# A change to a kernel

A Trainium2 kernel in raw Bass. Each change is traced through the code before it is run; then its result is given, and at the end why.

## The inputs

From the reference program:

~~~python
D_MODEL = 1024
BATCH = 1
SEQ = 512
DEPTH = 1
DEC_BATCH = 8
DEC_SEQ = 16
PAST_LEN = 128
CHUNK = 64
D_CONV = D_MODEL
CONV_W = 3
RET_HEADS = 4
RET_DK = D_MODEL // RET_HEADS
RET_DV = D_MODEL // RET_HEADS
D_RET_V = RET_HEADS * RET_DV
D_MIX = D_MODEL
ROPE_BASE = 10000.0
PEER_HEADS = 8
N_KEYS = 128
N_EXPERTS = N_KEYS * N_KEYS
PEER_TOPK = 16
D_KEY = 256
D_HALF = D_KEY // 2
PEER_BLOCK = 128
EPS = 1e-6
IN_SPLITS = (D_CONV, D_CONV, D_CONV, RET_HEADS * RET_DK, RET_HEADS * RET_DK, D_RET_V, D_RET_V, D_MIX, D_MIX)
D_IN = 3 * D_CONV + 2 * RET_HEADS * RET_DK + 2 * D_RET_V + 2 * D_MIX
kernel_name = 'hybrid_conv_retention_peer_stream_step'
_drawn_inputs = setup_inputs
def setup_inputs(seed: int = 0) -> dict:
    key = jax.random.key(seed)
    ks = jax.random.split(key, 15)
    nrm = jax.random.normal
    f32 = jnp.float32
    return {
        'x_prompt': nrm(ks[0], (BATCH, SEQ, D_MODEL), f32),
        'x_sample': nrm(ks[1], (DEC_BATCH, DEC_SEQ, D_MODEL), f32),
        'state_conv': nrm(ks[2], (DEPTH, DEC_BATCH, CONV_W - 1, D_CONV), f32),
        'state_ret': nrm(ks[3], (DEPTH, DEC_BATCH, RET_HEADS, RET_DK, RET_DV), f32) * RET_DK ** -0.5,
        'norm1_g': 1.0 + 0.02 * nrm(ks[4], (DEPTH, D_MODEL), f32),
        'w_in': nrm(ks[5], (DEPTH, D_MODEL, D_IN), f32) * D_MODEL ** -0.5,
        'conv_w': nrm(ks[6], (DEPTH, CONV_W, D_CONV), f32) * CONV_W ** -0.5,
        'w_out': nrm(ks[7], (DEPTH, D_MIX, D_MODEL), f32) * D_MIX ** -0.5,
        'norm2_g': 1.0 + 0.02 * nrm(ks[8], (DEPTH, D_MODEL), f32),
        'peer_wq': nrm(ks[9], (DEPTH, D_MODEL, PEER_HEADS * D_KEY), f32) * D_MODEL ** -0.5,
        'peer_subkeys': nrm(ks[10], (DEPTH, 2, N_KEYS, D_HALF), f32) * D_HALF ** -0.5,
        'peer_u': nrm(ks[11], (DEPTH, N_EXPERTS, D_MODEL), f32) * D_MODEL ** -0.5,
        'peer_v': nrm(ks[12], (DEPTH, N_EXPERTS, D_MODEL), f32) * PEER_HEADS ** -0.5,
        'final_g': 1.0 + 0.02 * nrm(ks[13], (D_MODEL,), f32),
    }
def setup_inputs(seed=0):
    import zlib
    import numpy as np
    out = dict(_drawn_inputs(seed))
    spreads = {}
    factors = {}
    for name, (base, spread) in spreads.items():
        noise = np.random.default_rng([zlib.crc32(name.encode()), seed]).standard_normal(out[name].shape)
        drawn = base * np.exp(spread * noise) if base else spread * noise
        out[name] = __import__('jax').numpy.asarray(drawn.astype(out[name].dtype))
    for name, factor in factors.items():
        out[name] = (out[name] * factor).astype(out[name].dtype)
    return out
~~~

## The kernel

This version passes the check below. Parts that the changes do not touch are left out, as marked.

~~~python
from contextlib import ExitStack
import numpy as np
import concourse.bass as bass
from concourse import mybir
from concourse.alu_op_type import AluOpType as ALU
F32 = mybir.dt.float32
F32R = mybir.dt.float32r
BF16 = mybir.dt.bfloat16
U32 = mybir.dt.uint32
ACT = mybir.ActivationFunctionType
AX = mybir.AxisListType
ds = bass.ds
P = 128
D = 1024
KT = D // P
PROMPT, STREAMS, STEP = 512, 8, 16
T = PROMPT + STREAMS * STEP
TT = T // P
PT = PROMPT // P
HALF = T // 2
PAST = 128
CONV_W = 3
HEADS, DK, DV = 4, 256, 256
PH, NKEY, TOPK = 8, 128, 16
SIDES = 2 * PH
KW = 6
GROUP = 4
NE_GROUPS = NKEY // GROUP
EPS = 1e-6
SPLITS = {n: i * KT for i, n in enumerate(("cb", "cc", "ch", "q", "k", "v", "rg", "ga", "gb"))}
A_MIX = 9 * KT
N_WOUT = KT
A_WQ = SIDES
# ... lines 34 to 36 left out
GT = 64
LOWEST = -3.0e38
ROUND = 2 * GROUP
FILL = 3
EARLY = 2 * TT * ROUND // GROUP + FILL
# ... lines 42 to 52 left out
    half = DK // 2
# ... lines 54 to 58 left out
    scale = DK ** -0.5
# ... lines 60 to 71 left out
    g16 = np.broadcast_to(np.exp(lg * STEP)[None, :], (P, HEADS))
# ... lines 73 to 81 left out
        self.eng, self.sem, self.base, self.n = eng, sem, 0, 0
# ... lines 83 to 91 left out
    def then(self, ins):
        self.mark(ins)
        self.eng.wait_ge(self.sem, self.base + self.n)
def build_program(nc, io):
    ctx = ExitStack()
    with ctx:
# ... lines 98 to 101 left out
        def take(cursor, shape, dt):
            n = int(np.prod(shape[1:])) * (2 if dt == BF16 else 4)
            n = (n + 31) // 32 * 32
            t = at(cursor[0], shape, dt)
            cursor[0] += n
            assert cursor[0] <= nc.sbuf_usable_end, cursor[0]
            return t
        def sem(name):
            return ctx.enter_context(nc.semaphore(name))
        base = [(nc.sbuf_base + 63) // 64 * 64]
        h_hi = take(base, [P, KT, T], F32R)
        h_lo = take(base, [P, KT, T], F32R)
# ... lines 114 to 117 left out
        ident = take(base, [P, P], F32)
        ones = take(base, [P, P], F32)
        g1 = take(base, [P, KT], F32)
        g2 = take(base, [P, KT], F32)
        ss = take(base, [P, TT], F32)
        rms = take(base, [P, TT], F32)
        rstd = take(base, [P, TT], F32)
        vs = take(base, [P, TT], F32)
        eps = take(base, [P, 1], F32)
        nothing = take(base, [P, 1], F32)
        after = base[0]
# ... lines 129 to 135 left out
        cos = take(r, [P, T], F32)
        sin = take(r, [P, T], F32)
# ... lines 138 to 141 left out
        g16 = take(r, [P, HEADS], F32)
# ... lines 143 to 152 left out
        xs = at(conv_from, [P, 2, D], F32)
        hf = at(conv_from + 8192, [P, 2, 512], F32)
        c = [after]
        m_hi = take(c, [P, KT, T], F32R)
        m_lo = take(c, [P, KT, T], F32R)
        newc = take(c, [P, KT, 2 + 2 * STREAMS], F32)
        c_in = take(c, [P, 4, T], F32)
# ... lines 160 to 162 left out
        convw = take(c, [P, KT, CONV_W], F32)
        sconv = take(c, [P, KT, 2 * STREAMS], F32)
        top = nc.sbuf_usable_end // 64 * 64
        wb = [top - 8 * D * 4]
# ... lines 167 to 178 left out
        qpT = take(k, [P, SIDES, T], F32)
        skT = take(k, [P, 2, NKEY], F32)
        q_cur = take(k, [P, SIDES, P], F32)
# ... lines 182 to 196 left out
        xs2 = at(after + 2 * KT * T * 4 + 1024, [P, 2, D], F32)
        hf2 = at(after + 2 * KT * T * 4 + 1024 + 8192, [P, 2, 512], F32)
# ... lines 199 to 202 left out
        gts = [take(o, [P, NKEY, GT], F32) for _ in range(2)]
        assert max(k[0], o[0]) <= top - 2 * T * 4
        e = [after]
        p_hi, p_lo = [], []
        for _ in range(2):
            p_hi.append(take(e, [P, GROUP, T], F32R))
            p_lo.append(take(e, [P, GROUP, T], F32R))
        al = take(e, [P, GROUP, T], F32)
        gr = take(e, [P, GROUP, T], F32)
        p32 = take(e, [P, T], F32)
        assert e[0] <= top - 8 * D * 4
        fin_g = at(after, [P, D], F32)
        fin_y = at(after + D * 4, [P, 2, D], F32)
        ps = ctx.enter_context(nc.psum_tensor("ps", [P, 8, 512], F32))
        gates = nc.dram_tensor("gates", [P, NKEY, T], F32).ap()
        acts = nc.dram_tensor("acts", [EARLY * GROUP, P, T], F32).ap()
        loaded = [sem(f"raw_loaded{u}") for u in range(GROUP)]
        hi_ready = sem("hi_ready")
        lo_ready = sem("lo_ready")
        a_used = sem("a_used")
        evac = sem("evac")
        consts = sem("norm_consts_loaded")
        ret_consts = sem("retention_consts_loaded")
        conv_consts = sem("conv_consts_loaded")
        peer_consts = sem("retrieval_consts_loaded")
        x_loaded = [sem(f"x_loaded{i}") for i in range(TT)]
# ... lines 229 to 236 stand in the diff
        qk_ready = sem("qk_ready")
        kvT_done = sem("kvT_done")
        kv_ready = sem("kv_ready")
# ... lines 240 to 246 left out
        sp_stored = sem("prompt_state_stored")
        st_stored = [sem(f"stream_state_stored{i}") for i in range(STREAMS)]
# ... lines 249 to 256 left out
        gate_used = sem("gate_used")
        c_used = sem("c_used")
        m_ready = sem("m_ready")
# ... lines 260 to 265 left out
        qcur_ready = sem("qcur_ready")
# ... lines 267 to 269 left out
        pickT_used = sem("pickT_used")
        iota_ready = sem("iota_ready")
        onehot_ready = sem("onehot_ready")
        onehot_used = sem("onehot_used")
        gt_ready = sem("gt_ready")
        gt_stored = [sem(f"gt_stored{i}") for i in range(2)]
        g_loaded = [sem(f"g_loaded{u}") for u in range(GROUP)]
        a_loaded = [sem(f"a_loaded{u}") for u in range(GROUP)]
        a_stored = [sem(f"a_stored{i}") for i in range(2)]
        p_mult = sem("p_mult")
        p_ready = sem("p_ready")
        y_ready = sem("y_ready")
        y_stored = [sem(f"y_stored{i}") for i in range(2)]
        fin_loaded = sem("fin_loaded")
        N_W0 = A_MIX
        N_WQ = N_W0 + N_WOUT
        N_U = N_WQ + A_WQ
        N_V = N_U + EARLY * GROUP
        N_C = N_V + EARLY * GROUP
        A_U = A_MIX + A_WQ
# ... lines 290 to 293 left out
        def _(sp):
            def tile_in(u, src, turn_, first=False):
                if not first:
                    sp.wait_ge(lo_ready, turn_ * GROUP + (u + 1 - GROUP))
                sp.dma_start(raw[:, u, :], src).then_inc(loaded[u], 16)
            def tile_of(t, i):
# ... lines 300 to 311 stand in the diff
                tile_in(u, io["w_in"][GROUP + u, :, :], 1)
            def state_of(name, h, s):
                return io[name][ds(h, 1), :, s, :, :].rearrange("o p a b -> (o p) a b")
            def states_out(g, which):
                for s in which:
                    sp.wait_ge(st_ready, g * (1 + STREAMS) + (s + 1))
                    if s == 0:
                        sp.dma_start(io["sp_out"][ds(g, 1), :, :, :].rearrange("o p a b -> (o p) (a b)"),
                                     sp_new[:, :]).then_inc(sp_stored, 16)
# ... lines 321 to 356 left out
            def acts_out(g, u):
                sp.wait_ge(evac, g * GROUP + (A_U + u + 1))
                sp.dma_start(tile_of(acts, g * GROUP + u), spill[:, u % 2, :]).then_inc(a_stored[u % 2], 16)
            with sp.Fori(0, EARLY - 1) as g:
# ... lines 361 to 369 stand in the diff
                src = gates[:, ds(g * GROUP + u, 1), :].rearrange("p o t -> p (o t)")
                sp.dma_start(gr[:, u, :], src).then_inc(g_loaded[u], 16)
                if early:
# ... lines 373 to 381 stand in the diff
                for u in range(GROUP):
                    pair_in(g, u)
                    tile_in(u, tile_of(io["peer_v"], g * GROUP + (u + GROUP)), g + (N_V // GROUP + 1))
# ... lines 385 to 390 left out
            with sp.Fori(EARLY + 1, NE_GROUPS - 1) as g:
                r_ = g * 2 + (N_C // GROUP - 2 * EARLY)
                for u in range(GROUP):
                    pair_in(g, u, early=False)
                    tile_in(u, tile_of(io["peer_v"], g * GROUP + (u - GROUP)), r_)
# ... lines 396 to 398 left out
            r_ = g * 2 + N_C // GROUP - 2 * EARLY
            for u in range(GROUP):
                pair_in(g, u, early=False)
                tile_in(u, io["peer_v"][(g - 1) * GROUP + u, :, :], r_)
            for u in range(GROUP):
                tile_in(u, io["peer_v"][g * GROUP + u, :, :], r_ + 1)
            sp.wait_ge(acc_added, 10 * NE_GROUPS)
            sp.dma_start(fin_g[:, :], io["final_g"]).then_inc(fin_loaded, 16)
            for tt in range(TT):
                sp.wait_ge(y_ready, tt + 1)
                sp.dma_start(io["y"][tt * P:(tt + 1) * P, :], fin_y[:, tt % 2, :]).then_inc(y_stored[tt % 2], 16)
            sp.wait_ge(y_stored[0], 16 * ((TT + 1) // 2))
            sp.wait_ge(y_stored[1], 16 * (TT // 2))
        @block.gpsimd
        def _(pool):
            def low(dst, u, n):
                pool.wait_ge(hi_ready, n + 1)
# ... lines 416 to 433 stand in the diff
                for u in range(GROUP):
                    low(B, u, i * (2 * GROUP) + (N_V + u))
# ... lines 436 to 451 left out
        def _(act):
            def high_a(u, n, a, ring_free=True):
                act.wait_ge(loaded[u], (n - u) * (16 // GROUP) + 16)
                if ring_free:
                    act.wait_ge(a_used, a - 3)
                nc.scalar.activation(wa_hi[u][:, :], raw[:, u, :], ACT.Copy).then_inc(hi_ready, 1)
            def high_b(u, n):
                act.wait_ge(loaded[u], (n - u) * (16 // GROUP) + 16)
                nc.scalar.activation(wb_hi[u][:, :], raw[:, u, :], ACT.Copy).then_inc(hi_ready, 1)
# ... lines 461 to 464 left out
            def out_of_psum(dst, par, func, a):
                act.wait_ge(a_used, a + 1)
                nc.scalar.activation(two(dst), tile_psum(par), func).then_inc(evac, 1)
            def norm_row(which, tt):
                n = which * TT + tt
                nc.scalar.activation(ps[:, 2:4, :].rearrange("p a b -> p (a b)"), x[:, tt, :], ACT.Square,
                                     accum_out=ss[:, tt:tt + 1]).then_inc(sum_done, 1)
# ... lines 472 to 481 stand in the diff
                if t in (1, 2):
                    for tt in range(4) if t == 1 else [4]:
                        act.wait_ge(kvT_done, g * TT + (tt + 1))
                        nc.scalar.activation(kv[:, tt, :], ps[:, 4 + tt % 4, :], ACT.Copy).then_inc(kv_ready, 1)
                if t == 4:
                    for et in range(2):
                        act.wait_ge(o_done, g * 2 + (et + 1))
                        nc.scalar.activation(o_sb[:, et, 0:PROMPT], ps[:, 6 - 2 * et, :], ACT.Copy).then_inc(o_ready, 1)
# ... lines 490 to 535 left out
                for t in range(8):
                    head_tile(h, t)
            for t in range(8):
                gb_tile(t)
            retention_end(HEADS - 1)
# ... lines 541 to 573 stand in the diff
                    a = i * GROUP + (A_MIX + u)
                    high_a((u + 2) % GROUP, i * GROUP + (N_WQ + u + 2), a + 2, not (first and u < 2))
                    if first and u == 0:
                        act.wait_ge(h_ready, 4 * TT)
                        act.dma_start(skT[:, :, :].rearrange("p a b -> p (a b)"), io["skT"]).then_inc(peer_consts, 16)
                        act.dma_start(iota16[:, :], io["iota16"]).then_inc(peer_consts, 16)
                    dst = qpT[:, ds(i * GROUP + u, 1), :].rearrange("p o t -> p (o t)")
                    out_of_psum(dst, u % 2, ACT.Copy, a)
            wq_tiles(0, True)
            with act.Fori(1, A_WQ // GROUP) as i:
                wq_tiles(i, False)
            def early_tile(j, t, first=False):
                a = j + (A_U + t)
                act.wait_ge(a_used, a + 1)
                if not (first and t < 2):
                    act.wait_ge(a_stored[t % 2], j * 8 + 16 * (t // 2))
                nc.scalar.activation(two(spill[:, t % 2, :]), tile_psum(t % 2), ACT.Gelu).then_inc(evac, 1)
            def next_high(j, t):
                high_a((t + 2) % GROUP, j + (N_U + t + 2), j + (A_U + t + 2))
            def queries(tt):
                nc.scalar.activation(q_cur[:, :, :], qpT[:, :, ds(tt * P, P)], ACT.Copy).then_inc(qcur_ready, 1)
            act.wait_ge(evac, A_U)
            queries(0)
            def retrieval_round(tt, first, last):
                j = tt * ROUND
                for t in range(ROUND):
                    next_high(j, t)
                    early_tile(j, t, first)
# ... lines 602 to 612 left out
            def gate_round(i, first):
                j = i * ROUND + TT * ROUND
                for t in range(ROUND):
                    half = t // GROUP
                    next_high(j, t)
                    early_tile(j, t)
                    if t % GROUP == 0:
                        if first:
                            act.wait_ge(pickT_used, 3 * TT)
                        else:
                            act.wait_ge(gt_stored[half], i * 16)
                    for n in range(4 * t, 4 * t + 4):
                        act.wait_ge(onehot_used, i * (4 * ROUND) + (n + 1))
                        src = ps[:, 4 + n % 4, :].rearrange("p (k t) -> p k t", t=4)
                        at_ = (n % (2 * ROUND)) * 4
                        nc.scalar.activation(gts[half][:, :, at_:at_ + 4], src, ACT.Copy).then_inc(gt_ready, 1)
                    if t % GROUP == GROUP - 1:
                        act.wait_ge(gt_ready, i * (4 * ROUND) + 4 * (t + 1))
                        act.dma_start(gates[:, :, ds(i * (2 * GT) + half * GT, GT)],
                                      gts[half][:, :, :]).then_inc(gt_stored[half], 16)
            gate_round(0, True)
            with act.Fori(1, TT) as i:
                gate_round(i, False)
            with act.Fori(EARLY - FILL, EARLY - 1) as g:
                for t in range(GROUP):
# ... lines 638 to 695 left out
        def _(dve):
            line = Line(dve, dve_chain)
            def then(ins, s, value):
# ... lines 699 to 735 stand in the diff
                a, b = qk_raw[:, src, :], qk_raw[:, src + 1, :]
                line.then(nc.vector.tensor_tensor(dst[:, 0, :], a, cos[:, :], ALU.mult))
# ... lines 738 to 783 left out
            def outputs(g):
                dve.wait_ge(orms_ready, g + 1)
                r_, v_ = sq[1], sq[0]
# ... lines 787 to 793 left out
                for et in range(2):
                    yr = yret[:, ds(g * 2 + et, 1), :].rearrange("p o t -> p (o t)")
                    line.then(nc.vector.tensor_tensor(o_sb[:, et, :], o_sb[:, et, :], r_, ALU.mult))
                    then(nc.vector.tensor_tensor(yr, yr, o_sb[:, et, :], ALU.mult), yret_ready, g * 2 + (et + 1))
            def gb_times(t):
# ... lines 799 to 805 stand in the diff
                g = h - 1
                scores(g)
# ... lines 808 to 842 left out
            with dve.Fori(0, KT) as ct:
# ... lines 844 to 852 left out
                line.then(nc.vector.scalar_tensor_tensor(cv[:, 0:CW], ub[:, 2:2 + CW], w[2], cv[:, 0:CW], ALU.mult, ALU.add))
                nr = newc[:, ds(ct, 1), :].rearrange("p o t -> p (o t)")
# ... lines 855 to 863 stand in the diff
                mh = m_hi[:, ds(ct, 1), :].rearrange("p o t -> p (o t)")
                ml = m_lo[:, ds(ct, 1), :].rearrange("p o t -> p (o t)")
                line.then(nc.vector.tensor_scalar(mh, y[:, :], 1.0, None, ALU.mult))
                nc.vector.tensor_tensor(ml, y[:, :], mh.bitcast(F32), ALU.subtract).then_inc(m_ready, 1)
                dve.wait_ge(m_ready, ct + 1)
            line.close(KT)
            def add_products(stage, odd, between=()):
                between = list(between)
                for n in range(10):
                    tt, dh = n // 2, n % 2
                    dve.wait_ge(acc_done, stage * 10 + (n + 1))
                    sl = x[:, tt, dh * 512:(dh + 1) * 512]
                    nc.vector.tensor_tensor(sl, sl, ps[:, acc_bank(n, odd), :], ALU.add).then_inc(acc_added, 1)
# ... lines 877 to 890 stand in the diff
            def settle():
                line.mark(nc.vector.memset(nothing[:, 0:1], 0.0))
            def top_sixteen(rows, less, values, places):
                every = list(enumerate(zip(rows, less)))
                settle()
                for s, (row, _) in every:
                    last = nc.vector.max(values[:, s, 0:8], row)
                line.then(last)
                settle()
                for s, (row, low) in every:
                    last = nc.vector.match_replace(low, values[:, s, 0:8], row, LOWEST)
                line.then(last)
                settle()
                for s, (row, low) in every:
                    nc.vector.max(values[:, s, 8:16], low)
                    last = nc.vector.max_index(places[:, s, 0:8], values[:, s, 0:8], row)
# ... lines 907 to 987 left out
            def weigh(g, par, early):
                def step(u):
                    if early:
                        dve.wait_ge(a_loaded[u], g * 16 + 16)
                    else:
                        dve.wait_ge(evac, g * GROUP + (A_U + u + 1))
                    dve.wait_ge(g_loaded[u], g * 16 + 16)
                    then(nc.vector.tensor_tensor(p32[:, :], al[:, u, :], gr[:, u, :], ALU.mult), p_mult,
                         g * GROUP + (u + 1))
                    line.then(nc.vector.tensor_copy(p_hi[par][:, u, :], p32[:, :]))
                    nc.vector.tensor_tensor(p_lo[par][:, u, :], p32[:, :], p_hi[par][:, u, :].bitcast(F32),
                                            ALU.subtract).then_inc(p_ready, 1)
                    dve.wait_ge(p_ready, g * GROUP + (u + 1))
# ... lines 1001 to 1023 left out
            def final_rows(tt):
                if tt >= 1:
# ... lines 1026 to 1030 left out
                    nc.vector.scalar_tensor_tensor(fin_y[:, (tt - 1) % 2, :], x[:, tt - 1, :], rstd[:, tt - 1:tt],
                                                   fin_g[:, :], ALU.mult, ALU.mult).then_inc(y_ready, 1)
            add_products(NE_GROUPS, 0, [lambda tt=tt: final_rows(tt) for tt in range(TT)])
# ... lines 1034 to 1053 stand in the diff
                    if not (first and n < 4):
                        pe.wait_ge(acc_added, stage * 10 + (n - 3))
                    out = ps[:, acc_bank(n, odd), :]
                    tok = slice(tt * P, (tt + 1) * P)
# ... lines 1058 to 1063 stand in the diff
                    last.then_inc(acc_done, 1)
                    if n % 2 and n < 2 * len(between):
                        between[n // 2]()
            def turn_rows(which, tt, xs_):
# ... lines 1068 to 1084 stand in the diff
                last.then_inc(kvT_done, 1)
            def score(j):
                n, bank, q0 = att_n[j], [5, 6, 7, 4, 5][j], j * P
                for d in range(2):
                    last = nc.tensor.matmul(ps[:, bank, 0:n], kT[:, d, q0:q0 + P], qT[:, d, q0:q0 + n],
                                            start=(d == 0), stop=(d == 1))
                last.then_inc(att_done, 1)
            def stream(g, s):
                pe.wait_ge(s_loaded[s], g * 16 + 16)
                for et in range(2):
                    for d in range(2):
                        last = nc.tensor.matmul(
# ... lines 1097 to 1107 left out
            def retention_step(g, t, first=False):
# ... lines 1109 to 1150 left out
                if t == 7:
                    pe.wait_ge(sq_ready, g * 2 + 2)
                    for hv in range(2):
                        for et in range(2):
                            last = nc.tensor.matmul(ps[:, 5 + 2 * hv, 0:HALF], ones[:, :],
# ... lines 1156 to 1169 left out
            with pe.Fori((HEADS * 8 + KT) // GROUP, A_MIX // GROUP) as i:
                for u in range(GROUP):
                    product(u, u % 2, i * GROUP + u, i * GROUP + u)
# ... lines 1173 to 1204 stand in the diff
                    last = nc.tensor.transpose(ps[:, 4, i * P:(i + 1) * P], pick[:, i, :], ident[:, :])
                last.then_inc(pickT_done, 1)
            retrieval_round(0, True)
            with pe.Fori(1, TT) as tt:
                retrieval_round(tt, False)
            def gate_round(i, first):
                for t in range(ROUND):
                    early_up(i * ROUND + TT * ROUND, t)
                    for par in range(2):
                        blk = 2 * t + par
                        pe.wait_ge(onehot_ready, i * (6 * ROUND) + 3 * (blk + 1))
                        for q in range(2):
# ... lines 1217 to 1220 left out
                            for w in range(4):
                                b = q * 4 + w
                                for part in range(3):
                                    last = nc.tensor.matmul(bank[:, :, w], eq2[:, par, :, b], ew[:, par, part, :, b],
                                                            start=(part == 0), stop=(part == 2))
                            last.then_inc(onehot_used, 1)
            pe.wait_ge(pickT_used, TT * 3)
            gate_round(0, True)
            with pe.Fori(1, TT) as i:
                gate_round(i, False)
            with pe.Fori(EARLY - FILL, EARLY) as g:
                for t in range(GROUP):
# ... lines 1233 to 1241 stand in the diff
            with pe.Fori(0, (EARLY - 1) // 2) as i:
                down(i * 2, 0, i * (2 * GROUP) + (N_V + GROUP - 1), wb)
                down(i * 2 + 1, 1, i * (2 * GROUP) + (N_V + 2 * GROUP - 1), wa)
# ... lines 1245 to 1285 left out
    io, named = {}, {}
    for name, a in arrays.items():
        named["in_" + name] = a
        io[name] = nc.dram_tensor("in_" + name, a.shape, mybir.dt.from_np(a.dtype), kind="ExternalInput").ap()
    for name, shape in OUTS.items():
        io[name] = nc.dram_tensor("out_" + name, shape, F32, kind="ExternalOutput").ap()
# ... lines 1292 to 1295 left out
    sp = got["out_sp_out"].transpose(0, 2, 1, 3).reshape(1, 1, HEADS, DK, DV)
# ... lines 1297 to 1299 left out
~~~

## The check

Each version is built for the chip and then run in the instruction-level simulator with its race detector on. The run must end, and the outputs must be finite and agree with the reference within bounds. A version can fail by a data race, a semaphore race, a deadlock, NaN or inf, wrong values, a read of memory that it has not written, or a refusal by the build. The simulator fills memory that was never written with NaN and refuses most reads of bytes that still belong to an earlier tile. The race detector takes semaphore waits and drains, with what follows from them, as order. Queue order serves between TensorE's matmuls and transposes, except in the row-tile case below; on another engine it does not order a compute instruction's write after an earlier compute instruction's read, whatever the distance. It also counts as data races, when nothing orders them, two engines on one PSUM bank and 32-partition quadrant, reads included; two matmuls from different row tiles of one tiling mode into one bank and quadrant; and two Pool instructions in which different Q7 cores both read or both write the same 16 partitions, the cores being counted from each operand's start partition. A wait on an engine's compute instruction covers its earlier compute instructions. Most reads of SBUF or PSUM bytes last written under another tensor's name are refused, padding included.

## Change 1, to the kernel above

~~~diff
--- before.py
+++ after.py
@@ -229,8 +229,10 @@
         rms_ready = sem("rms_ready")
         sum_done = sem("sum_done")
         tabs_loaded = sem("decays_loaded")
+        factor_ready = sem("factor_ready")
         xs_ready = sem("xs_ready")
         xsT_done = sem("xsT_done")
+        h_split = sem("h_split")
         h_ready = sem("h_ready")
         eps_ready = sem("eps_ready")
         dve_chain = sem("dve_chain")
@@ -300,12 +302,9 @@
                 return t[ds(i, 1), :, :].rearrange("o p f -> (o p) f")
             for tt in range(TT):
                 sp.dma_start(x[:, tt, :], io["x"][tt * P:(tt + 1) * P, :]).then_inc(x_loaded[tt], 16)
-            small = [(ident, "ident"), (ones, "ones"), (g1, "norm1_g"), (g2, "norm2_g")]
-            for t, n in small:
-                sp.dma_start(t[:, :], io[n]).then_inc(consts, 16)
             for u in range(GROUP):
                 tile_in(u, io["w_in"][u, :, :], 0, first=True)
-            for t, n in ((cos, "cos"), (sin, "sin"), (g16, "g16")):
+            for t, n in ((cos, "cos"), (sin, "sin"), (g16, "g16"), (ones, "ones"), (g2, "norm2_g")):
                 sp.dma_start(t[:, :], io[n]).then_inc(ret_consts, 16)
             sp.dma_start(kcol[:, :, :].rearrange("p a b -> p (a b)"), io["kcol"]).then_inc(ret_consts, 16)
             for u in range(GROUP):
@@ -361,9 +360,6 @@
                 for u in range(GROUP):
                     tile_in(u, tile_of(io["u_t"], g * GROUP + (u + GROUP)), g + (N_U // GROUP + 1))
                     acts_out(g, u)
-            for u in range(GROUP):
-                tile_in(u, io["peer_v"][u, :, :], N_V // GROUP)
-                acts_out(EARLY - 1, u)
             def pair_in(g, u, first=False, early=True):
                 if not first:
                     sp.wait_ge(p_mult, g * GROUP + (u + 1 - GROUP))
@@ -373,9 +369,13 @@
                     sp.dma_start(al[:, u, :], tile_of(acts, g * GROUP + u)).then_inc(a_loaded[u], 16)
             for i in range(2):
                 sp.wait_ge(gt_stored[i], 16 * (T // GT // 2))
+                sp.wait_ge(a_stored[i], 16 * ((EARLY - 2) * GROUP // 2))
+            for u in range(GROUP):
+                pair_in(0, u, first=True)
+                tile_in(u, io["peer_v"][u, :, :], N_V // GROUP)
+                acts_out(EARLY - 1, u)
+            for i in range(2):
                 sp.wait_ge(a_stored[i], 16 * (EARLY * GROUP // 2))
-            for u in range(GROUP):
-                pair_in(0, u, first=True)
             for u in range(GROUP):
                 tile_in(u, io["peer_v"][GROUP + u, :, :], N_V // GROUP + 1)
             with sp.Fori(1, EARLY - 1) as g:
@@ -416,18 +416,36 @@
                 hi, lo = dst
                 nc.gpsimd.tensor_tensor(lo[u][:, :], raw[:, u, :], hi[u][:, :].bitcast(F32),
                                         ALU.subtract).then_inc(lo_ready, 1)
+            def rows_low(which, tt, hf_):
+                for b in range(2):
+                    pool.wait_ge(h_split, which * 2 * TT + 2 * tt + b + 1)
+                    f = hf_[:, b, :].rearrange("p (k t) -> p k t", k=4)
+                    hs = (slice(None), slice(4 * b, 4 * b + 4), slice(tt * P, (tt + 1) * P))
+                    nc.gpsimd.tensor_tensor(h_lo[hs], f, h_hi[hs].bitcast(F32), ALU.subtract).then_inc(h_ready, 1)
             A, B = (wa_hi, wa_lo), (wb_hi, wb_lo)
-            with pool.Fori(0, A_MIX // GROUP) as i:
+            for tt in range(TT - 1):
+                rows_low(0, tt, hf)
+            low(A, 0, 0)
+            rows_low(0, TT - 1, hf)
+            for u in range(1, GROUP):
+                low(A, u, u)
+            with pool.Fori(1, A_MIX // GROUP) as i:
                 for u in range(GROUP):
                     low(A, u, i * GROUP + u)
             for u in range(GROUP):
                 low(B, u, N_W0 + u)
             for u in range(GROUP):
                 low(A, u, N_W0 + GROUP + u)
+            for tt in range(TT - 1):
+                rows_low(1, tt, hf2)
+            low(A, 0, N_WQ)
+            rows_low(1, TT - 1, hf2)
+            for u in range(1, GROUP):
+                low(A, u, N_WQ + u)
             pool.wait_ge(acc_added, 10)
             nc.gpsimd.iota(iotaK[:, :, :], [[1, NKEY], [0, BLK]], base=0, channel_multiplier=0,
                            allow_small_or_imprecise_dtypes=True).then_inc(iota_ready, 1)
-            with pool.Fori(0, A_WQ // GROUP + EARLY) as i:
+            with pool.Fori(1, A_WQ // GROUP + EARLY) as i:
                 for u in range(GROUP):
                     low(A, u, i * GROUP + (N_WQ + u))
             with pool.Fori(0, (EARLY - 1) // 2) as i:
@@ -472,10 +490,21 @@
                 act.wait_ge(sum_done, n + 1)
                 nc.scalar.activation(rms[:, tt:tt + 1], ss[:, tt:tt + 1], ACT.Sqrt, bias=eps[:, 0:1],
                                      scale=1.0 / D).then_inc(rms_ready, 1)
+            def scale_rows(which, tt, xs_):
+                act.wait_ge(factor_ready, which * TT + tt + 1)
+                if tt >= 2:
+                    act.wait_ge(xsT_done, which * 2 * TT + 2 * (tt - 1))
+                nc.scalar.activation(xs_[:, tt % 2, :], x[:, tt, :], ACT.Copy,
+                                     scale=rstd[:, tt:tt + 1]).then_inc(xs_ready, 1)
+            act.dma_start(ident[:, :], io["ident"]).then_inc(consts, 16)
+            act.dma_start(g1[:, :], io["norm1_g"]).then_inc(consts, 16)
             act.wait_ge(eps_ready, 1)
             for tt in range(TT):
                 act.wait_ge(x_loaded[tt], 16)
                 norm_row(0, tt)
+                if tt:
+                    scale_rows(0, tt - 1, xs)
+            scale_rows(0, TT - 1, xs)
             high_a(0, 0, 0, False)
             high_a(1, 1, 1, False)
             def retention_step(g, t):
@@ -541,33 +570,44 @@
             act.wait_ge(gate_used, KT)
             act.dma_start(convw[:, :, :].rearrange("p a b -> p (a b)"), io["conv_w"]).then_inc(conv_consts, 16)
             act.dma_start(sconv[:, :, :].rearrange("p a b -> p (a b)"), io["state_conv"]).then_inc(conv_consts, 16)
-            def conv_tiles(ct, first, last):
+            def conv_tile(ct, u, first=False):
+                if u == 0 and not first:
+                    act.wait_ge(c_used, ct)
+                out_of_psum(c_in[:, u, :], u % 2, ACT.Sigmoid if u == 3 else ACT.Copy, ct * GROUP + (HEADS * 8 + KT + u))
+            def conv_tiles(ct, first=False):
                 for u in range(GROUP):
                     a = ct * GROUP + (HEADS * 8 + KT + u)
-                    if not (last and u >= 2):
-                        high_a((u + 2) % GROUP, a + 2, a + 2)
-                    else:
-                        if u == 2:
-                            for s in [sp_stored] + st_stored:
-                                act.wait_ge(s, 16 * HEADS)
-                        high_b(2 * u - 4, N_W0 + 2 * u - 4)
-                        high_b(2 * u - 3, N_W0 + 2 * u - 3)
-                    if u == 0 and not first:
-                        act.wait_ge(c_used, ct)
-                    out_of_psum(c_in[:, u, :], u % 2, ACT.Sigmoid if u == 3 else ACT.Copy, a)
-            conv_tiles(0, True, False)
+                    high_a((u + 2) % GROUP, a + 2, a + 2)
+                    conv_tile(ct, u, first)
+            conv_tiles(0, first=True)
             with act.Fori(1, KT - 1) as ct:
-                conv_tiles(ct, False, False)
-            conv_tiles(KT - 1, False, True)
-            for u in range(GROUP):
+                conv_tiles(ct)
+            high_a(2, A_MIX - 2, A_MIX - 2)
+            conv_tile(KT - 1, 0)
+            high_a(3, A_MIX - 1, A_MIX - 1)
+            for s in [sp_stored] + st_stored:
+                act.wait_ge(s, 16 * HEADS)
+            high_b(0, N_W0)
+            conv_tile(KT - 1, 1)
+            high_b(1, N_W0 + 1)
+            high_b(2, N_W0 + 2)
+            conv_tile(KT - 1, 2)
+            high_b(3, N_W0 + 3)
+            for u in range(2):
+                high_a(u, N_W0 + GROUP + u, A_MIX + u)
+            conv_tile(KT - 1, 3)
+            for u in range(2, GROUP):
                 high_a(u, N_W0 + GROUP + u, A_MIX + u)
             act.wait_ge(newc_ready, KT)
             act.dma_start(io["newc"], newc[:, :, :].rearrange("p a b -> p (a b)")).then_inc(out_stored, 16)
             for tt in range(TT):
                 act.wait_ge(acc_added, 2 * (tt + 1))
                 norm_row(1, tt)
+                if tt < TT - 1:
+                    scale_rows(1, tt, xs2)
             act.wait_ge(out_stored, 16)
             high_a(0, N_WQ, 0, False)
+            scale_rows(1, TT - 1, xs2)
             high_a(1, N_WQ + 1, 0, False)
             def wq_tiles(i, first):
                 for u in range(GROUP):
@@ -699,37 +739,30 @@
                 ins.then_inc(s, 1)
                 dve.wait_ge(s, value)
             nc.vector.memset(eps[:, :], EPS).then_inc(eps_ready, 1)
-            def newton(r_, t_, mean_, scale, shift):
-                line.then(nc.vector.tensor_tensor(t_, r_, r_, ALU.mult))
-                line.then(nc.vector.tensor_scalar(vs[:, 0:1], mean_, scale, shift, ALU.mult, ALU.add))
-                line.then(nc.vector.tensor_tensor(t_, t_, vs[:, 0:1], ALU.mult))
-                line.then(nc.vector.tensor_scalar(t_, t_, -0.5, 1.5, ALU.mult, ALU.add))
-                line.then(nc.vector.tensor_tensor(r_, r_, t_, ALU.mult))
             def row_factor(which, tt):
                 dve.wait_ge(rms_ready, which * TT + tt + 1)
-                c_ = slice(tt, tt + 1)
-                line.then(nc.vector.reciprocal(rstd[:, c_], rms[:, c_]))
-                newton(rstd[:, c_], rms[:, c_], ss[:, c_], 1.0 / D, EPS)
-            def normed(which, tt, xs_):
-                row_factor(which, tt)
-                if tt >= 2:
-                    dve.wait_ge(xsT_done, which * 2 * TT + 2 * (tt - 1))
-                nc.vector.tensor_scalar(xs_[:, tt % 2, :], x[:, tt, :], rstd[:, tt:tt + 1], None,
-                                        ALU.mult).then_inc(xs_ready, 1)
+                r_, t_, m_ = (t[:, tt:tt + 1] for t in (rstd, rms, ss))
+                line.then(nc.vector.reciprocal(r_, t_))
+                line.then(nc.vector.tensor_tensor(t_, r_, r_, ALU.mult))
+                line.then(nc.vector.tensor_scalar(m_, m_, 1.0 / D, EPS, ALU.mult, ALU.add))
+                line.then(nc.vector.tensor_tensor(t_, t_, m_, ALU.mult))
+                line.then(nc.vector.tensor_scalar(t_, t_, -0.5, 1.5, ALU.mult, ALU.add))
+                then(nc.vector.tensor_tensor(r_, r_, t_, ALU.mult), factor_ready, which * TT + tt + 1)
             def split_rows(which, tt, hf_, gain):
                 for b in range(2):
                     dve.wait_ge(xsT_done, which * 2 * TT + 2 * tt + b + 1)
+                    if tt:
+                        dve.wait_ge(h_ready, which * 2 * TT + 2 * (tt - 1) + b + 1)
                     gb = gain[:, 4 * b:4 * b + 4].unsqueeze(2).broadcast_to([P, 4, P])
                     src = ps[:, b, :].rearrange("p (k t) -> p k t", k=4)
                     f = hf_[:, b, :].rearrange("p (k t) -> p k t", k=4)
                     hs = (slice(None), slice(4 * b, 4 * b + 4), slice(tt * P, (tt + 1) * P))
                     line.then(nc.vector.tensor_tensor(f, src, gb, ALU.mult))
-                    line.then(nc.vector.tensor_copy(h_hi[hs], f))
-                    nc.vector.tensor_tensor(h_lo[hs], f, h_hi[hs].bitcast(F32), ALU.subtract).then_inc(h_ready, 1)
-            dve.wait_ge(consts, 16 * 4)
+                    nc.vector.tensor_copy(h_hi[hs], f).then_inc(h_split, 1)
+            dve.wait_ge(consts, 16 * 2)
             for tt in range(TT + 1):
                 if tt < TT:
-                    normed(0, tt, xs)
+                    row_factor(0, tt)
                 if tt:
                     split_rows(0, tt - 1, hf, g1)
             def rotate(h, src, dst, n):
@@ -799,7 +832,7 @@
                 dve.wait_ge(evac, HEADS * 8 + t + 1)
                 nc.vector.tensor_tensor(yret[:, t, :], yret[:, t, :], qk_raw[:, t % GROUP, :],
                                         ALU.mult).then_inc(gate_used, 1)
-            dve.wait_ge(ret_consts, 16 * 4)
+            dve.wait_ge(ret_consts, 16 * 6)
             rotate_q(0)
             rotate_k(0)
             def head_round(h, first):
@@ -855,9 +888,10 @@
                 line.then(nc.vector.tensor_copy(nr[:, 0:2], ub[:, PROMPT:PROMPT + 2]))
                 nc.vector.tensor_copy(nr[:, 2:].rearrange("p (b s) -> p b s", b=STREAMS), uv[:, :, STEP:]).then_inc(newc_ready, 1)
                 dve.wait_ge(newc_ready, ct + 1)
-                dve.wait_ge(evac, ct * 4 + (HEADS * 8 + KT + 4))
+                dve.wait_ge(evac, ct * 4 + (HEADS * 8 + KT + 3))
                 line.then(nc.vector.tensor_tensor(y[:, 0:PROMPT], cv[:, 0:PROMPT], cb[:, 0:PROMPT], ALU.mult))
                 line.then(nc.vector.tensor_tensor(streams_of(y[:, PROMPT:T]), cvs, streams_of(cb[:, PROMPT:T]), ALU.mult))
+                dve.wait_ge(evac, ct * 4 + (HEADS * 8 + KT + 4))
                 line.then(nc.vector.tensor_tensor(y[:, :], y[:, :], ga, ALU.mult))
                 nc.vector.tensor_tensor(y[:, :], y[:, :], yret[:, ds(ct, 1), :].rearrange("p o t -> p (o t)"), ALU.add).then_inc(c_used, 1)
                 dve.wait_ge(c_used, ct + 1)
@@ -877,14 +911,12 @@
                     if n % 2 and n < 2 * len(between):
                         between[n // 2]()
             def norm_step(tt):
-                if 1 <= tt <= TT:
-                    normed(1, tt - 1, xs2)
-                if tt >= 3:
-                    split_rows(1, tt - 3, hf2, g2)
+                if tt < TT:
+                    row_factor(1, tt)
+                if tt:
+                    split_rows(1, tt - 1, hf2, g2)
             add_products(0, 0, [lambda tt=tt: norm_step(tt) for tt in range(TT)])
             norm_step(TT)
-            norm_step(TT + 1)
-            norm_step(TT + 2)
             dve.wait_ge(peer_consts, 16 * 2)
             dve.wait_ge(h_ready, 4 * TT)
             K_PER = 8 + 1 + 8 + 1 + 3 + 6 + 2 + 1 + 3
@@ -1034,20 +1066,22 @@
             final_rows(TT)
         @block.tensor
         def _(pe):
-            def product(u, par, n, a, wait_evac=True):
+            def product(u, par, n, a, wait_evac=True, rows_from=None):
                 pe.wait_ge(lo_ready, n + 1)
                 if wait_evac:
                     pe.wait_ge(evac, a - 1)
                 for hv in range(2):
                     out = ps[:, 2 * par + hv, 0:HALF]
                     tok = slice(hv * HALF, (hv + 1) * HALF)
+                    if rows_from is not None:
+                        pe.wait_ge(h_ready, rows_from + 2 * -(-(hv + 1) * HALF // P))
                     for k in range(KT):
                         cols = slice(k * P, (k + 1) * P)
                         nc.tensor.matmul(out, wa_hi[u][:, cols], h_hi[:, k, tok], start=(k == 0), stop=False)
                         nc.tensor.matmul(out, wa_hi[u][:, cols], h_lo[:, k, tok], start=False, stop=False)
                         last = nc.tensor.matmul(out, wa_lo[u][:, cols], h_hi[:, k, tok], start=False, stop=(k == KT - 1))
                 last.then_inc(a_used, 1)
-            def by_token(lhs, rhs, stage, odd, first=False, between=()):
+            def by_token(lhs, rhs, stage, odd, ready, first=False, between=()):
                 between = list(between)
                 for n in range(10):
                     tt, dh = n // 2, n % 2
@@ -1058,6 +1092,8 @@
                     cols = slice(dh * 512, (dh + 1) * 512)
                     for i, ((lh, ll), (rh, rl)) in enumerate(zip(lhs, rhs)):
                         e_ = i == len(lhs) - 1
+                        if n == 0:
+                            ready(i)
                         nc.tensor.matmul(out, lh[:, tok], rh[:, cols], start=(i == 0), stop=False)
                         nc.tensor.matmul(out, ll[:, tok], rh[:, cols], start=False, stop=False)
                         last = nc.tensor.matmul(out, lh[:, tok], rl[:, cols], start=False, stop=e_)
@@ -1068,17 +1104,16 @@
                 pe.wait_ge(xs_ready, which * TT + tt + 1)
                 for b in range(2):
                     if tt:
-                        pe.wait_ge(h_ready, which * 2 * TT + 2 * (tt - 1) + b + 1)
+                        pe.wait_ge(h_split, which * 2 * TT + 2 * (tt - 1) + b + 1)
                     for k in range(4):
                         cols = slice((4 * b + k) * P, (4 * b + k + 1) * P)
                         last = nc.tensor.transpose(ps[:, b, k * P:(k + 1) * P], xs_[:, tt % 2, cols], ident[:, :])
                     last.then_inc(xsT_done, 1)
-            pe.wait_ge(consts, 16 * 4)
+            pe.wait_ge(consts, 16 * 2)
             for tt in range(TT):
                 turn_rows(0, tt, xs)
-            pe.wait_ge(h_ready, 2 * TT)
             def head_tile(h, t, first=False):
-                product(t % GROUP, t % 2, h * 8 + t, h * 8 + t, not (first and t < 2))
+                product(t % GROUP, t % 2, h * 8 + t, h * 8 + t, not (first and t < 2), 0 if first and t == 0 else None)
             def turn_kv(tt):
                 for i, src in enumerate((kT[:, 0, :], kT[:, 1, :], vT[:, 0, :], vT[:, 1, :])):
                     last = nc.tensor.transpose(ps[:, 4 + tt % 4, i * P:(i + 1) * P], src[:, tt * P:(tt + 1) * P], ident[:, :])
@@ -1173,32 +1208,35 @@
             wb = [(wb_hi[u][:, :], wb_lo[u][:, :]) for u in range(GROUP)]
             wa = [(wa_hi[u][:, :], wa_lo[u][:, :]) for u in range(GROUP)]
             def norm_step(tt):
-                if tt >= 2:
-                    turn_rows(1, tt - 2, xs2)
-            pe.wait_ge(m_ready, KT)
-            pe.wait_ge(lo_ready, N_W0 + N_WOUT)
+                if tt:
+                    turn_rows(1, tt - 1, xs2)
+            def w_out_ready(i):
+                pe.wait_ge(lo_ready, N_W0 + i + 1)
+                pe.wait_ge(m_ready, i + 1)
             pe.wait_ge(evac, A_MIX)
             pe.wait_ge(yret_ready, 2 * HEADS)
-            by_token([(m_hi[:, kk, :], m_lo[:, kk, :]) for kk in range(KT)], wb + wa, 0, 0, first=True,
+            by_token([(m_hi[:, kk, :], m_lo[:, kk, :]) for kk in range(KT)], wb + wa, 0, 0, w_out_ready, first=True,
                      between=[lambda tt=tt: norm_step(tt) for tt in range(TT)])
             norm_step(TT)
-            norm_step(TT + 1)
-            pe.wait_ge(h_ready, 4 * TT)
-            with pe.Fori(0, A_WQ // GROUP) as i:
+            for u in range(GROUP):
+                product(u, u % 2, N_WQ + u, A_MIX + u, rows_from=2 * TT if u == 0 else None)
+            with pe.Fori(1, A_WQ // GROUP) as i:
                 for u in range(GROUP):
                     product(u, u % 2, i * GROUP + (N_WQ + u), i * GROUP + (A_MIX + u))
             pe.wait_ge(peer_consts, 16 * 2)
             def early_up(j, t):
                 product(t % GROUP, t % 2, j + (N_U + t), j + (A_U + t))
             def retrieval_round(tt, first):
+                if first:
+                    early_up(0, 0)
                 pe.wait_ge(qcur_ready, tt + 1)
-                if not first:
-                    pe.wait_ge(pickT_used, tt * 3)
-                for s in range(SIDES):
+                for s in [*range(4, SIDES), *range(4)]:
+                    if s == 0 and not first:
+                        pe.wait_ge(pickT_used, tt * 3)
                     last = nc.tensor.matmul(ps[:, 4 + s // 4, (s % 4) * NKEY:(s % 4 + 1) * NKEY], q_cur[:, s, :],
                                             skT[:, s % 2, :], start=True, stop=True)
                 last.then_inc(s_done, 1)
-                for t in range(ROUND):
+                for t in range(1 if first else 0, ROUND):
                     early_up(tt * ROUND, t)
                 pe.wait_ge(pick_ready, tt * 2 + 2)
                 for i in range(3):
@@ -1233,9 +1271,10 @@
                     early_up(g * GROUP, t)
             pe.wait_ge(gt_ready, 2 * T // BLK)
             def down(g, par, n, ring):
-                pe.wait_ge(lo_ready, n + 1)
-                pe.wait_ge(p_ready, g * GROUP + GROUP)
-                by_token([(p_hi[par][:, u, :], p_lo[par][:, u, :]) for u in range(GROUP)], ring, g + 1, 1 - par)
+                def ready(u):
+                    pe.wait_ge(lo_ready, n + (u + 2 - GROUP))
+                    pe.wait_ge(p_ready, g * GROUP + (u + 1))
+                by_token([(p_hi[par][:, u, :], p_lo[par][:, u, :]) for u in range(GROUP)], ring, g + 1, 1 - par, ready)
             def up(g):
                 for u in range(GROUP):
                     product(u, u % 2, g * (2 * GROUP) + (N_C - 2 * EARLY * GROUP - GROUP + u), g * GROUP + (A_U + u))
~~~

### Trace

1. Inventory, in diff order.
- New semaphores `factor_ready` and `h_split`.
- SP: `ident` and `g1` leave the SP queue. `ones` and `g2` now count on `ret_consts` (4 DMAs become 6).
- SP: the last `acts_out` group moves behind `pair_in(0, ...)`, with a new wait on `a_stored` at 16*42.
- Pool: `rows_low` writes `h_lo` and increments `h_ready`. The order of `low` calls around it changes.
- ACT: `scale_rows` writes `xs`/`xs2`. ACT loads `ident` and `g1`. The conv tail and w_out loads are reordered.
- DVE: `row_factor` works in place on `rms` and `ss`. `split_rows` stops at `h_hi` and increments `h_split`. `ret_consts` waits for 96. The conv evac wait is split, and `norm_step` is shortened.
- PE: `product` gets `rows_from`, and `by_token` gets `ready`. `turn_rows` waits on `h_split`. The waits `h_ready, 2 * TT` and `h_ready, 4 * TT` go. Score matmuls are reordered, and one `early_up` moves forward.

2. Constants. ACT issues two DMAs on `consts`, total 32; PE and DVE wait `16 * 2`. On `ret_consts` come `cos`, `sin`, `g16`, `ones`, `g2` and `kcol`, six DMAs, total 96, and DVE waits `16 * 6`. Both are full totals, so partial completions of several DMAs cannot satisfy them early. PE's use of `ones` follows `sq_ready`; its producer is left out, so nothing is decided there.

3. SP early loads. EARLY = 2*5*8/4+3 = 23. The loop stores groups 0..21, 44 DMAs per `a_stored` slot. Could the wait for 672 be filled by later DMAs' partial increments? `early_tile` waits `a_stored[t % 2], j * 8 + 16 * (t // 2)` before refilling a spill slot, so DMA k of a slot is issued only after k-1 completed. When DMA 44 is issued the value is already at least 688. The acts of group 0 have landed. The full wait, `16 * (EARLY * GROUP // 2)`, stands before `pair_in(1, ...)`.

4. Do the early `al`/`gr` loads hit live bytes? They lie at after+40960..61440, over `q_cur` and perhaps parts of the gate buffers. `gt_stored` at 80 each (5 per half) covers the gate stores and, through `gt_ready` and `onehot_used`, the PE and DVE work behind them. `e[0] <= top - 8 * D * 4` keeps them below the weight ring. The allocation of `spill` is left out, so its place is not settled. The assert `max(k[0], o[0]) <= top - 2 * T * 4` reserves exactly its 5120 bytes at the top, but does not name it.

5. Phase-1 row pipeline, liveness. ACT's `scale_rows(0,2)` waits `xsT_done` 2, and `scale_rows(0,4)` waits 6. DVE runs factor(0), factor(1), split(0), factor(2), split(1), and so on. Pool's `rows_low(0,0..3)` needs `h_split` 1..8. `split_rows(0,4)` waits `h_ready` 7 and 8, which Pool gives before `low(A, 0, 0)`. `low(A, 0, 0)` needs `high_a(0)`, issued by ACT after `scale_rows(0,4)`. No cycle. The `hf` overwrite is guarded by the `h_ready` wait.

6. PE's first product. `head_tile(0,0,first)` calls `product(0, 0, 0, 0, False, 0)`. With HALF = 320, `-(-(hv + 1) * HALF // P)` is 3 for hv=0 and 5 for hv=1, so the waits are `h_ready` 6 and 10. As token coverage this is right: columns 0..319 need rows 0..2. Bank use is a separate question: `out = ps[:, 2 * par + hv, 0:HALF]` is bank 0 for hv=0 and bank 1 for hv=1. Those are the transpose banks: `nc.tensor.transpose(ps[:, b, ...])`, which DVE reads through `src = ps[:, b, :]`.

7. Is DVE's read of bank 0 for tt=4 ordered before the hv=0 matmul?
- PE issues `turn_rows(0,4)`, having waited `h_split` 7 and 8, which concern tt=3.
- It then waits `lo_ready` 1, with no evac wait, and `h_ready` 6.
- `lo_ready` 1 comes from `low(A, 0, 0)`, which Pool issues after `rows_low(0,3)` and before `rows_low(0,4)`. It implies `h_split` 8, not 9.
- Its `hi_ready` 1 comes after ACT's `scale_rows(0,4)`, hence after `factor_ready` 5. DVE increments that in `row_factor(0,4)`, before `split_rows(0,3)` and `split_rows(0,4)`.

Nothing implies `h_split` 9. DVE's `tensor_tensor(f, src, gb, ALU.mult)` on bank 0 for tt=4 is released by `xsT_done` 9, while PE may go on through the bank 1 transposes straight into a `start=True` matmul into bank 0. The removed `h_ready, 2 * TT` wait supplied that order. The Trainium skill's PSUM page says two engines on one bank and quadrant at once collide, and requires a semaphore guard by bank. The call site of the first `head_tile` is left out, so a wait there is not visible.

8. The second site is fully printed. `norm_step(TT)` does `turn_rows(1,4)`. Then `product(0, 0, N_WQ, A_MIX, rows_from=2 * TT)` waits `lo_ready` N_WQ+1, `evac` A_MIX-1 (already met) and `h_ready` 10+6 = 16 before writing bank 0. Pool runs `low(A, 0, N_WQ)` before `rows_low(1, TT - 1, hf2)`, so it implies `h_split` 18 at most. The bank 0 split for tt=4 is `h_split` 19. ACT's `high_a(0, N_WQ)` precedes `scale_rows(1,4)` and adds nothing about that split. The DVE read and the PE write are unordered here too. For hv=1 the wait is 20, so bank 1 is safe.

9. Phase-2 overlays. `xs2` starts at after+41984, past `newc` (ends 41536), over `c_in`. ACT writes it after `acc_added` 2 and `factor_ready`, both after DVE's conv work. `qpT` over `newc` follows the `out_stored` wait. `wa_hi[0]` is rewritten after `acc_added` 10, when by_token has finished. These close.

10. PE `ready` waits. `down` with n = N_V+3 waits `lo_ready` N_V+1..N_V+4 for u=0..3, and `p_ready` g*4+u+1. `w_out_ready(i)` waits N_W0+i+1 and `m_ready` i+1. All precede the first matmul that uses each operand.

11. Scores and conv tail. Banks 5..7 are written first; bank 4 (s=0..3) waits `pickT_used`. DVE's earlier score reads precede `pick_ready`, on which PE waited. In the tail, `high_a(0, ..., A_MIX)` needs `a_used` 69 and `high_a(1)` 70. The last product needs `evac` 70, given by `conv_tile(KT-1,1)` beforehand. No cycle.

12. Weighing. No deadlock or wrong count was found. The fault is PSUM bank 0: the first half-product after each row-norm phase waits for the rows it reads, but not for DVE to finish reading the last transposed rows out of the same bank. The missing order holds on every schedule. It should be met first in phase 1 and again at the fully printed `wq` site. The forecast is a data race between the PE write and the DVE read.

Verdict before the run: it fails with a data race (chance of passing: 4 in 100).

### Result

The version failed with a data race.

~~~text
PsumBankConflict: PSUM bank conflict (core 0): PE WRITE(ps) and the earlier DVE READ(ps) both use PSUM bank 0, partitions 0-31, and nothing orders them: the earlier instruction is DVE instruction #48 and engine PE is only synchronized with DVE instructions through #47.
Prior Instruction I-2909 : DVE TensorTensor wait:S[h_ready]>=7 out=[dt.float32@b42_90_set:[[1024, 128], [1, 512]]] in=[dt.float32@ps_set:[[4096, 128], [1, 512]], dt.float32@b15_63_set:[[8, 128], [1, 4], [0, 128]]] op=AluOpType.mult  update:S[dve_chain]++1
Current Instruction I-5054 :  PE Matmult wait:S[h_ready]>=6 out=[dt.float32@ps_set:[[4096, 128], [1, 320]]] in=[dt.float32r@b1_49_set:[[5120, 128], [1, 320]], dt.float32r@b5_53_set:[[1024, 128], [1, 128]]] start_tensor_calc=True stop_tensor_calc=False tile_size=(128, 128) tile_position=(0, 0) 
~~~

## Trying a fix

Steps 6 and 7 found this, and step 8 its twin. I-5054 is hv=0 waiting `h_ready` 6; I-2909 is the tt=4, b=0 split waiting `h_ready` 7. Both products pass `rows_from`, so one `h_split` wait in `product`, 9 or 19 for bank 0, mends both sites.

~~~diff
--- before.py
+++ after.py
@@ -1075,4 +1075,5 @@
                     tok = slice(hv * HALF, (hv + 1) * HALF)
                     if rows_from is not None:
+                        pe.wait_ge(h_split, rows_from + 2 * (TT - 1) + hv + 1)
                         pe.wait_ge(h_ready, rows_from + 2 * -(-(hv + 1) * HALF // P))
                     for k in range(KT):
~~~

The `h_split` increment rides on the copy that follows the waited bank read, so 9 and 19 free bank 0, 10 and 20 bank 1. No cycle arises: the last split needs only transposes that PE has already issued and `h_ready` 7 or 17, which Pool gives before the `low` that PE awaited. The early first half stays. What may remain is a fault this one hid, likeliest in overlays such as `spill`, `al` or the weight ring. Chance of passing: 77 in 100.

The patched version passed the check.

The run confirms that the patched version passes; it was not run on a chip. The patch cures the fault. It gives up the overlap of the first half-product with the tt=4 bank 0 split. The hv=1 wait adds no order, since `h_ready` 10 or 20 already implies it. The forecast's "`h_ready` 7 or 17" holds for bank 0; the bank 1 split needs 8 or 18, also given before `low`. The printed code shows no further place to mend.

## Why change 1 failed

A wait for the rows that a matmul reads need not free the bank that it writes: `h_ready` 6 or 16 says nothing about the tt=4 read of bank 0. Before the change, `pe.wait_ge(h_ready, 2 * TT)` and `pe.wait_ge(h_ready, 4 * TT)` gave that order. That two engines' accesses to one bank and 32-partition quadrant must be ordered is in the check and in the Trainium skill's PSUM page. By that page an overlap on a chip raises `PSUM_COLLISION` and corrupts the read, and the matmul may also overwrite the transposed rows. The missing order permits that overlap but does not force it, so a run on a chip could go wrong.

The trace in hindsight. The forecast was right, and step 7 decided it with "Nothing implies `h_split` 9". Step 7's doubt about the left-out call site is settled: the matmul came with nothing newer than DVE #47. Step 8's second site has the same gap, but the message does not reach it, and no run tested it alone. The patched version closes it through the same line. Step 4 rests on left-out allocations ("perhaps parts of the gate buffers"), as does step 9's `qpT` over `newc`; step 11's score reads rest on left-out DVE lines. The patched version's pass reports no fault there.

To carry over. When a full wait is narrowed to the rows that a matmul reads, check separately that its output bank is free: earlier accesses by other engines to that PSUM bank and quadrant, reads included, must be ordered before the matmul. A wait that already implies this is enough, as `h_ready` 10 or 20 is for bank 1; otherwise the order is missing, and a wait such as the patch's supplies it.
